# A change to a kernel

A Trainium2 kernel in Tile. Each change is traced through the code before it is run; then its result is given, and at the end why.

## The inputs

From the reference program:

~~~python
D_MODEL = 1024
BATCH = 1
SEQ = 512
DEPTH = 2
GRID_W = 64
CTX_LEN = 256
NORM_EPS = 1e-6
N_MOD = 6
MASK_VALUE = -1e30
POOL_WINDOWS = (2, 4, 8, 16)
N_POOL_GROUPS = len(POOL_WINDOWS)
POOL_GROUP_DIM = D_MODEL // 8
D_POOL = N_POOL_GROUPS * POOL_GROUP_DIM
HEAD_DIM = 64
N_Q_HEADS = D_MODEL // 128
N_KV_HEADS = N_Q_HEADS // 4
GQA_GROUP = N_Q_HEADS // N_KV_HEADS
D_ATTN = N_Q_HEADS * HEAD_DIM
D_KV = N_KV_HEADS * HEAD_DIM
WINDOW = 128
ATTN_BLOCK = 128
ROPE_THETA = 10000.0
ROPE_AXIS_DIM = HEAD_DIM // 2
ROPE_FREQS = ROPE_AXIS_DIM // 2
CHUNK = 128
N_SG_GROUPS = 4
D_SG = D_MODEL // 2
SG_GROUP_DIM = D_SG // N_SG_GROUPS
N_BRANCHES = 3
OFF_Q = D_POOL
OFF_K = OFF_Q + D_ATTN
OFF_V = OFF_K + D_KV
OFF_U = OFF_V + D_KV
OFF_SV = OFF_U + D_SG
OFF_GATE = OFF_SV + D_SG
D_IN = OFF_GATE + N_BRANCHES * D_MODEL
D_FF = -(-8 * D_MODEL // (3 * 256)) * 256
kernel_name = 'hybrid_pool_swa_gmlp_dit'
_drawn_inputs = setup_inputs
def setup_inputs(seed: int = 0) -> dict:
    key = jax.random.key(seed)
    ks = jax.random.split(key, 24)
    f32 = jnp.float32
    def nrm(k, shape, scale):
        return jax.random.normal(k, shape, f32) * scale
    def gain(k, shape):
        return 1.0 + 0.02 * jax.random.normal(k, shape, f32)
    return {
        'x': nrm(ks[0], (BATCH, SEQ, D_MODEL), 1.0),
        'c': nrm(ks[1], (BATCH, D_MODEL), 1.0),
        'ctx': nrm(ks[2], (BATCH, CTX_LEN, D_MODEL), 1.0),
        'c_ctx': nrm(ks[3], (D_MODEL,), 1.0),
        'w_mod': nrm(ks[4], (DEPTH, D_MODEL, N_MOD * D_MODEL), 0.5 * D_MODEL ** -0.5),
        'b_mod': nrm(ks[5], (DEPTH, N_MOD * D_MODEL), 0.02),
        'norm1_gain': gain(ks[6], (DEPTH, D_MODEL)),
        'norm2_gain': gain(ks[7], (DEPTH, D_MODEL)),
        'w_in': nrm(ks[8], (DEPTH, D_MODEL, D_IN), D_MODEL ** -0.5),
        'w_pool': nrm(ks[9], (DEPTH, N_POOL_GROUPS, POOL_GROUP_DIM, POOL_GROUP_DIM), POOL_GROUP_DIM ** -0.5),
        'pool_scale': gain(ks[10], (DEPTH, D_POOL)),
        'attn_sink': nrm(ks[11], (DEPTH, N_Q_HEADS), 0.5),
        'sg_v_gain': gain(ks[12], (DEPTH, D_SG)),
        'w_spatial': nrm(ks[13], (DEPTH, N_SG_GROUPS, CHUNK, CHUNK), CHUNK ** -0.5),
        'b_spatial': gain(ks[14], (DEPTH, N_SG_GROUPS, CHUNK)),
        'w_br_pool': nrm(ks[15], (DEPTH, D_POOL, D_MODEL), D_POOL ** -0.5),
        'w_br_attn': nrm(ks[16], (DEPTH, D_ATTN, D_MODEL), D_ATTN ** -0.5),
        'w_br_sg': nrm(ks[17], (DEPTH, D_SG, D_MODEL), D_SG ** -0.5),
        'w_out': nrm(ks[18], (DEPTH, D_MODEL, D_MODEL), D_MODEL ** -0.5),
        'w_ffn_in': nrm(ks[19], (DEPTH, D_MODEL, 2 * D_FF), D_MODEL ** -0.5),
        'w_ffn_out': nrm(ks[20], (DEPTH, D_FF, D_MODEL), D_FF ** -0.5),
        'final_gain': gain(ks[21], (D_MODEL,)),
    }
def setup_inputs(seed=0):
    import zlib
    import numpy as np
    out = dict(_drawn_inputs(seed))
    spreads = {}
    factors = {'ctx': 3.536,
     'norm1_gain': 7.299,
     'norm2_gain': 6.701,
     'pool_scale': 8.0,
     'attn_sink': 8.0,
     'sg_v_gain': 8.0,
     'b_spatial': 8.0,
     'final_gain': 2.746}
    for name, (base, spread) in spreads.items():
        noise = np.random.default_rng([zlib.crc32(name.encode()), seed]).standard_normal(out[name].shape)
        drawn = base * np.exp(spread * noise) if base else spread * noise
        out[name] = __import__('jax').numpy.asarray(drawn.astype(out[name].dtype))
    for name, factor in factors.items():
        out[name] = (out[name] * factor).astype(out[name].dtype)
    return out
~~~

## The kernel

This version passes the check below. Parts that the changes do not touch are left out, as marked.

~~~python
import math
from contextlib import ExitStack
import concourse.bass as bass
import concourse.tile as tile
from concourse import mybir
from concourse.masks import make_identity
from concourse._compat import with_exitstack
F32 = mybir.dt.float32
F32R = mybir.dt.float32r
BF16 = mybir.dt.bfloat16
AF = mybir.ActivationFunctionType
ALU = mybir.AluOpType
AX = mybir.AxisListType
P = 128
D = 1024
KT = D // P
SEQ = 512
CTX = 256
DEPTH = 2
EPS = 1e-6
GRID_W = 64
HD = 64
NQ = 8
OFF_Q, OFF_K, OFF_V, OFF_U, OFF_SV, OFF_GATE = 512, 1024, 1152, 1280, 1792, 2304
DFF = 2816
NF = DFF // P
FCH = 4
NEG = -1.0e30
class Stream:
    def __init__(self, name, t0, T, r):
        self.name, self.t0, self.T, self.r = name, t0, T, r
        self.NB = T // P
    @property
    def cols(self):
        return slice(self.t0, self.t0 + self.T)
@with_exitstack
def hybrid_dit_kernel(ctx, tc, I, out):
# ... lines 38 to 53 stand in the diff
    NT = CTX + SEQ
# ... lines 55 to 61 stand in the diff
    identb = cst.tile([P, P], BF16, name="identb")
    V.tensor_copy(identb, ident)
    ones = cst.tile([P, P], F32, name="ones")
    V.memset(ones, 1.0)
    half_neg = cst.tile([P, 8], F32, name="half_neg")
    V.memset(half_neg, -0.5)
    maskp = cst.tile([P, P], BF16, name="maskp")
    maskn = cst.tile([P, P], BF16, name="maskn")
    for m, sgn in ((maskp, 1), (maskn, -1)):
        G.memset(m, 0.0)
        G.affine_select(out=m, in_=m, compare_op=ALU.is_ge, fill=NEG, base=0,
                        pattern=[[sgn, P]], channel_multiplier=-sgn)
    cosT = cst.tile([P, SEQ], F32, name="cosT")
    sinT = cst.tile([P, SEQ], F32, name="sinT")
    edge = cst.tile([P, 4, 2, 8], F32, name="edge")
    rowsA = cst.tile([64, P], F32, name="rowsA")
    rowsB = cst.tile([96, P], F32, name="rowsB")
    R_C, R_CC, R_N1, R_N2, R_PS, R_SG = 0, 8, 16, 32, 48, 56
    for r0, src in ((R_C, I["c"].rearrange("b (a p) -> (b a) p", p=P)),
                    (R_CC, I["c_ctx"].rearrange("(a p) -> a p", p=P)),
                    (R_N1, I["norm1_gain"].rearrange("l (a p) -> (l a) p", p=P)),
                    (R_N2, I["norm2_gain"].rearrange("l (a p) -> (l a) p", p=P)),
                    (R_PS, I["pool_scale"].rearrange("l (a p) -> (l a) p", p=P)),
                    (R_SG, I["sg_v_gain"].rearrange("l (a p) -> (l a) p", p=P))):
        n = src.shape[0]
        nc.scalar.dma_start(rowsA[r0:r0 + n, :], src)
    nc.scalar.dma_start(rowsB, I["b_mod"].rearrange("l (a p) -> (l a) p", p=P))
    X = cst.tile([P, KT, NT], F32, name="X")
    ssx = cst.tile([P, NT // P], F32, name="ssx")
    xin = {}
    for s in (SC, SX):
        src = I["ctx"] if s is SC else I["x"]
        for b2 in range(s.T // 256):
            xt = act.tile([P, 2, D], F32, tag="S8", name=f"xin_{s.name}{b2}")
            nc.scalar.dma_start(xt, src[0, b2 * 256:(b2 + 1) * 256, :].rearrange("(b p) d -> p b d", p=P))
            for b in range(2):
                xin[s.t0 // P + b2 * 2 + b] = xt[:, b, :]
    colsA = cst.tile([P, 64], F32, name="colsA")
    colsB = cst.tile([P, 96], F32, name="colsB")
    for rows, cols, n in ((rowsA, colsA, 64), (rowsB, colsB, 96)):
        ps = pmain("ps_rows")
        T_.transpose(ps[:, :n], rows, ident[:n, :n])
        V.tensor_copy(cols, ps[:, :n])
    scv = cst.tile([P, KT, 32], F32, name="scv")
    V.memset(scv, 0.0)
    for r in range(2):
        S.activation(scv[:, :, r], colsA[:, r * 8:r * 8 + 8], AF.Silu)
    sink_b = cst.tile([P, DEPTH * NQ], F32, name="sink_b")
    nsink_b = cst.tile([P, DEPTH * NQ], F32, name="nsink_b")
    for b in range(NT // P):
        junk = act.tile([P, D], F32, tag="S8", name=f"junk{b}")
        S.activation(junk, xin[b], AF.Square, accum_out=ssx[:, b:b + 1])
        for k4 in range(2):
            ps = pmain(f"ps_xt{b}_{k4}")
            for k in range(4):
                T_.transpose(ps[:, k * P:(k + 1) * P], xin[b][:, (k4 * 4 + k) * P:(k4 * 4 + k + 1) * P], ident)
            V.tensor_copy(X[:, k4 * 4:k4 * 4 + 4, b * P:(b + 1) * P], ps.rearrange("p (k t) -> p k t", k=4))
    modv, A1, A2 = {}, {}, {}
    for l in range(DEPTH):
# ... lines 121 to 128 stand in the diff
            mv = raw.rearrange("p (t j c) -> p j t c", j=4, c=32)
# ... lines 130 to 135 stand in the diff
                        mT.rearrange("p (t c) -> p t c", c=32)[:, :, 0:2],
                        colsB[:, l * 48 + q * 16:l * 48 + (q + 1) * 16].unsqueeze(2).to_broadcast([P, 16, 2]),
                        ALU.add)
        if q == 0 or q == 2:
            dst, o, rg = (A1[l], 8, R_N1) if q == 0 else (A2[l], 32, R_N2)
# ... lines 141 to 146 stand in the diff
        S.activation(wh, raw_ap, AF.Copy)
        V.tensor_tensor(wl, raw_ap, wh.bitcast(F32), ALU.subtract)
        return wh, wl
    def units(src, kt, nm):
        n = src.shape[1]
        per = 2048 // kt
        un = 1024 // kt
        for c0 in range(0, n, per):
            w = min(per, n - c0)
            raw = rawp.tile([P, kt, w], F32, tag="raw", name=f"raw_{nm}_{c0}")
            nc.sync.dma_start(raw, src[:, c0:c0 + w].rearrange("(k p) n -> p k n", p=P))
            for u0 in range(0, w, un):
                uw = min(un, w - u0)
                wh, wl = split_unit(raw[:, :, u0:u0 + uw], kt, uw, f"{nm}_{c0}_{u0}")
# ... lines 161 to 173 stand in the diff
                m = min(per, n - a)
                t = act.tile([P, m, T], F32R, tag="S8", name=f"{nm}{x}{a}")
                lst += [t[:, i, :] for i in range(m)]
        return H, L
    def split_act(H, L, src):
        S.activation(H, src, AF.Copy)
        V.tensor_tensor(L, src, H.bitcast(F32), ALU.subtract)
    def act_tile(n, T, nm, dt=F32):
        return act.tile([P, n, T], dt, tag="S8", name=nm)
    def rstd(ss_ap, nb, nm, div):
        v = sml.tile([P, 8], F32, tag="rv", name=f"v_{nm}")[:, :nb]
        V.tensor_scalar(v, ss_ap, 1.0 / div, EPS, ALU.mult, ALU.add)
        rs = sml.tile([P, 8], F32, tag="rs", name=f"rs_{nm}")[:, :nb]
        G.tensor_tensor(rs, v, half_neg[:, :nb], ALU.pow)
        return rs
    def rstd_cols(s, ss, nm):
        rs = rstd(ss, s.NB, nm, D)
        dg = t2(f"dg_{nm}", s.T)
        V.tensor_tensor(dg.rearrange("p (b t) -> p b t", t=P),
                        ident.unsqueeze(1).to_broadcast([P, s.NB, P]),
                        rs.unsqueeze(2).to_broadcast([P, s.NB, P]), ALU.mult)
        ps = pmain(f"ps_rb_{nm}")
        T_.matmul(ps[:, :s.T], ones, dg, start=True, stop=True)
        rb = t2(f"rb_{nm}", s.T)
        V.tensor_copy(rb, ps[:, :s.T])
        return rb
# ... lines 200 to 206 stand in the diff
        H, L = pair_tiles(KT, s.T, nm)
        for k in range(KT):
            t = t2(f"t_{nm}{k}", s.T)
            V.tensor_tensor(t, X[:, k, s.cols], rb, ALU.mult)
# ... lines 211 to 224 stand in the diff
        sw = t2(f"sw_{nm}")
        V.stream_shuffle(sw, ps, shuf)
        G.tensor_tensor(sw, sw, sinT, ALU.mult)
        V.tensor_tensor(dst, ps, cosT, ALU.mult)
        V.tensor_tensor(dst, dst, sw, ALU.add)
# ... lines 230 to 236 stand in the diff
        else:
            S.activation(k, ps, AF.Copy)
        kh = t2(f"kh{l}{s.name}", s.T, F32R)
# ... lines 240 to 259 stand in the diff
            q = t2(f"q{nm}", s.T)
            if rot:
                rope(ps, q, f"q{nm}")
            else:
                S.activation(q, ps, AF.Copy)
# ... lines 265 to 423 stand in the diff
                pg = pmain(f"pg{nm0}{br}{n}")[:, :s.T]
# ... lines 425 to 430 stand in the diff
                    V.scalar_tensor_tensor(yacc[n], tg, 1.0, pb, ALU.add, ALU.mult)
                else:
                    V.scalar_tensor_tensor(tg, tg, 1.0, pb, ALU.add, ALU.mult)
                    if bi == 1:
                        G.tensor_tensor(yacc[n], yacc[n], tg, ALU.add)
                    else:
                        if n % per == 0:
                            for x in range(2):
                                t = act.tile([P, per, s.T], F32R, tag="S8", name=f"yo{nm0}{n}{x}")
                                yo[x].extend(t[:, i, :] for i in range(per))
# ... lines 441 to 513 stand in the diff
    ssf = cst.tile([P, 4, KT], F32, name="ssf")
    def last_tile(s, n):
        ps = pmain(f"ps_yt{n}")
        for b in range(4):
            T_.transpose(ps[:, b * P:(b + 1) * P], X[:, n, CTX + b * P:CTX + (b + 1) * P], ident)
        for b in range(4):
            junk = t2(f"jf{n}{b}", P)
            S.activation(junk, ps[:, b * P:(b + 1) * P], AF.Square, accum_out=ssf[:, b, n:n + 1])
# ... lines 522 to 528 stand in the diff
    for b in range(4):
        y = yt[b // 2][:, b % 2, :]
        if b % 2:
            S.activation(y, y, AF.Copy, scale=rs[:, b:b + 1])
        else:
            V.tensor_scalar(y, y, rs[:, b:b + 1], None, ALU.mult)
        (nc.sync if b % 2 else nc.scalar).dma_start(out[0, b * P:(b + 1) * P, :], y)
_INS = ["x", "c", "ctx", "c_ctx", "w_mod", "b_mod", "norm1_gain", "norm2_gain", "w_in", "w_pool", "pool_scale",
        "attn_sink", "sg_v_gain", "w_spatial", "b_spatial", "w_br_pool", "w_br_attn", "w_br_sg", "w_out",
        "w_ffn_in", "w_ffn_out", "final_gain"]
def _shape_constants():
    import numpy as np
    nf = HD // 4
    inv = np.float32(10000.0) ** (-np.arange(nf, dtype=np.float32) / np.float32(nf))
    t = np.arange(SEQ)
    ang = {0: (t // GRID_W).astype(np.float32)[:, None] * inv[None, :],
           1: (t % GRID_W).astype(np.float32)[:, None] * inv[None, :]}
    cos = np.zeros((P, SEQ), np.float32)
    sin = np.zeros((P, SEQ), np.float32)
    for p in range(P):
        a = ang[(p // 32) % 2][:, p % 16]
        cos[p] = np.cos(a)
        sin[p] = np.sin(a) * (-1.0 if p % 32 < 16 else 1.0)
    edge = np.ones((4, 2, 8), np.float32)
    for g in range(4):
        h = 1 << g
        for j in range(8):
            edge[g, 0, j] = 2 * h / min(2 * h, j + h)
            edge[g, 1, j] = 2 * h / min(2 * h, 8 - j + h)
    return {"cos": cos, "sin": sin, "edge": np.ascontiguousarray(np.broadcast_to(edge.reshape(1, 64), (P, 64)))}
# ... lines 559 to 574 left out
~~~

## The check

Each version is built for the chip and then run in the instruction-level simulator with its race detector on. The run must end, and the outputs must be finite and agree with the reference within bounds. A version can fail by a data race, a semaphore race, a deadlock, NaN or inf, wrong values, a read of memory that it has not written, or a refusal by the build. The simulator fills memory that was never written with NaN and refuses most reads of bytes that still belong to an earlier tile. Tile gives a tile its slot at its first write; tiles of one tag take their slots in the order in which the code first writes them, while other ready work may be reordered; a deadlock over slots is found when the kernel is built.

## Change 1, to the kernel above

~~~diff
--- before.py
+++ after.py
@@ -38,16 +38,14 @@
     nc = tc.nc
     V, S, G, T_ = nc.vector, nc.scalar, nc.gpsimd, nc.tensor
     cst = ctx.enter_context(tc.tile_pool(name="cst", bufs=1))
-    lay = ctx.enter_context(tc.tile_pool(name="lay", bufs=1))
-    rawp = ctx.enter_context(tc.tile_pool(name="rawp", bufs=2))
+    rawp = ctx.enter_context(tc.tile_pool(name="rawp", bufs=5))
     hlp = ctx.enter_context(tc.tile_pool(name="hlp", bufs=3))
     act = ctx.enter_context(tc.tile_pool(name="act", bufs=11))
-    tmp = ctx.enter_context(tc.tile_pool(name="tmp", bufs=6))
+    tmp = ctx.enter_context(tc.tile_pool(name="tmp", bufs=8))
     att = ctx.enter_context(tc.tile_pool(name="att", bufs=2))
     sml = ctx.enter_context(tc.tile_pool(name="sml", bufs=4))
     ps_m = ctx.enter_context(tc.tile_pool(name="ps_m", bufs=3, space=bass.MemoryType.PSUM))
-    ps_s = ctx.enter_context(tc.tile_pool(name="ps_s", bufs=1, space=bass.MemoryType.PSUM))
-    ps_t = ctx.enter_context(tc.tile_pool(name="ps_t", bufs=1, space=bass.MemoryType.PSUM))
+    ps_s = ctx.enter_context(tc.tile_pool(name="ps_s", bufs=2, space=bass.MemoryType.PSUM))
     ps_y = ctx.enter_context(tc.tile_pool(name="ps_y", bufs=1, space=bass.MemoryType.PSUM))
     SC = Stream("c", 0, CTX, 1)
     SX = Stream("x", CTX, SEQ, 0)
@@ -55,7 +53,7 @@
     def pmain(nm):
         return ps_m.tile([P, 512], F32, tag="pm", name=nm)
     def t2(nm, n=512, dt=F32):
-        t = tmp.tile([P, 512], dt, tag="t2", name=nm)
+        t = tmp.tile([P, 528], dt, tag="t2", name=nm)
         return t[:, :n]
     ident = cst.tile([P, P], F32, name="ident")
     make_identity(nc, ident)
@@ -121,15 +119,18 @@
         modv[l] = cst.tile([P, 48, 2], F32, name=f"modv{l}")
         A1[l] = cst.tile([P, KT, 2], F32, name=f"A1_{l}")
         A2[l] = cst.tile([P, KT, 2], F32, name=f"A2_{l}")
-    def emit_mod(l, q):
-        ps = pmain(f"ps_mod{l}{q}")
-        for k in range(KT):
-            raw = rawp.tile([P, 2048], F32, tag="raw", name=f"wm{l}{q}{k}")
-            nc.sync.dma_start(raw, I["w_mod"][l, k * P:(k + 1) * P, q * 2048:(q + 1) * 2048])
-            mv = raw.rearrange("p (t j c) -> p j t c", j=4, c=32)
-            for j in range(4):
-                T_.matmul(ps[32 * j:32 * j + 32, :].rearrange("p (t c) -> p t c", c=32),
-                          scv[:, k, :], mv[:, j], start=(k == 0), stop=(k == KT - 1))
+    def mod_steps(l, q):
+        ps = ps_y.tile([P, 512], F32, tag="py", name=f"ps_mod{l}{q}")
+        for h in range(2):
+            for k in range(KT):
+                raw = rawp.tile([P, 1024], F32, tag="raw", name=f"wm{l}{q}{k}{h}")
+                nc.sync.dma_start(raw, I["w_mod"][l, k * P:(k + 1) * P, q * 2048 + h * 1024:q * 2048 + (h + 1) * 1024])
+                mv = raw.rearrange("p (t j c) -> p j t c", j=4, c=32)
+                for j in range(4):
+                    T_.matmul(ps[32 * j:32 * j + 32, h * 256:(h + 1) * 256].rearrange("p (t c) -> p t c", c=32),
+                              scv[:, k, :], mv[:, j], start=(k == 0), stop=(k == KT - 1))
+                if k % 2:
+                    yield
         mT = t2(f"mT{l}{q}")
         V.transpose(mT, ps)
         V.tensor_tensor(modv[l][:, q * 16:(q + 1) * 16, :],
@@ -141,6 +142,19 @@
             V.scalar_tensor_tensor(dst, modv[l][:, o:o + 8, :], 1.0,
                                    colsA[:, rg + l * 8:rg + l * 8 + 8].unsqueeze(2).to_broadcast([P, 8, 2]),
                                    ALU.add, ALU.mult)
+    class Filler:
+        def __init__(self):
+            self.gens = []
+        def add(self, gen):
+            self.gens.append(gen)
+        def tick(self):
+            for g in list(self.gens):
+                if next(g, self) is self:
+                    self.gens.remove(g)
+        def drain(self):
+            while self.gens:
+                self.tick()
+    fill = Filler()
     def split_unit(raw_ap, kt, n, nm):
         wh = hlp.tile([P, kt, n], F32R, tag="WH", name=f"wh_{nm}")
         wl = hlp.tile([P, kt, n], F32R, tag="WL", name=f"wl_{nm}")
@@ -149,25 +163,27 @@
         return wh, wl
     def units(src, kt, nm):
         n = src.shape[1]
-        per = 2048 // kt
-        un = 1024 // kt
+        per = 1024 // kt // P * P
         for c0 in range(0, n, per):
             w = min(per, n - c0)
             raw = rawp.tile([P, kt, w], F32, tag="raw", name=f"raw_{nm}_{c0}")
             nc.sync.dma_start(raw, src[:, c0:c0 + w].rearrange("(k p) n -> p k n", p=P))
-            for u0 in range(0, w, un):
-                uw = min(un, w - u0)
-                wh, wl = split_unit(raw[:, :, u0:u0 + uw], kt, uw, f"{nm}_{c0}_{u0}")
-                for j in range(0, uw, P):
-                    yield wh[:, :, j:j + P], wl[:, :, j:j + P]
+            wh, wl = split_unit(raw, kt, w, f"{nm}_{c0}")
+            for j in range(0, w, P):
+                yield wh[:, :, j:j + P], wl[:, :, j:j + P]
     def gemm(ps, w, kt, H, L):
-        wh, wl = w
+        gemms([(ps, w)], kt, H, L)
+    def gemms(pw, kt, H, L):
         for k in range(kt):
-            T_.matmul(ps, wh[:, k, :], H[k], start=(k == 0), stop=False)
-            T_.matmul(ps, wh[:, k, :], L[k], start=False, stop=False)
-            T_.matmul(ps, wl[:, k, :], H[k], start=False, stop=(k == kt - 1))
+            for ps, (wh, wl) in pw:
+                T_.matmul(ps, wh[:, k, :], H[k], start=(k == 0), stop=False)
+                T_.matmul(ps, wh[:, k, :], L[k], start=False, stop=False)
+                T_.matmul(ps, wl[:, k, :], H[k], start=False, stop=(k == kt - 1))
     def pair_tiles(n, T, nm):
         per = 2048 // T
+        if 2 * n <= per:
+            t = act.tile([P, 2, n, T], F32R, tag="S8", name=f"{nm}hl")
+            return [t[:, 0, i, :] for i in range(n)], [t[:, 1, i, :] for i in range(n)]
         H, L = [], []
         for lst, x in ((H, "h"), (L, "l")):
             for a in range(0, n, per):
@@ -200,7 +216,8 @@
     def token_ss(s, acc, nm):
         ps = pmain(f"ps_ss_{nm}")
         for b in range(s.NB):
-            T_.matmul(ps[:, b:b + 1], acc[:, b * P:(b + 1) * P], ones[:, 0:1], start=True, stop=True)
+            for i, a in enumerate(acc):
+                T_.matmul(ps[:, b:b + 1], a[:, b * P:(b + 1) * P], ones[:, 0:1], start=(i == 0), stop=(i == len(acc) - 1))
         return ps[:, :s.NB]
     def modulated(s, ss, A, Sh, nm):
         rb = rstd_cols(s, ss, nm)
@@ -211,14 +228,14 @@
             V.tensor_scalar(t, t, A[:, k, s.r:s.r + 1], Sh[:, k, s.r:s.r + 1], ALU.mult, ALU.add)
             split_act(H[k], L[k], t)
         return H, L
-    def add_square(s, k, acc, nm):
-        if k == 0:
-            S.activation(acc, X[:, k, s.cols], AF.Square)
+    def add_square(s, n, acc, nm):
+        q = t2(f"sq_{nm}{n}", s.T)
+        S.activation(q, X[:, n, s.cols], AF.Square)
+        if n == 0 or n == KT - 1:
+            acc.append(q)
         else:
-            q = t2(f"sq_{nm}{k}", s.T)
-            S.activation(q, X[:, k, s.cols], AF.Square)
-            G.tensor_tensor(acc, acc, q, ALU.add)
-    KHL = [cst.tile([P, NT], F32R, name=f"KHL{g}") for g in range(2)]
+            G.tensor_tensor(acc[0], acc[0], q, ALU.add)
+    KK = [cst.tile([P, 2, NT], F32R, name=f"KK{g}") for g in range(2)]
     vtm = cst.tile([P, NT // P, P], F32, name="vtm")
     shuf = [(i + 16) % 32 for i in range(32)]
     def rope(ps, dst, nm):
@@ -230,7 +247,8 @@
     def keys_values(s, l, H, L, rot):
         us = units(I["w_in"][l][:, OFF_K:OFF_U], KT, f"kv{l}{s.name}")
         ps = pmain(f"ps_k{l}{s.name}")[:, :s.T]
-        gemm(ps, next(us), KT, H, L)
+        psv = pmain(f"ps_v{l}{s.name}")[:, :s.T]
+        gemms([(ps, next(us)), (psv, next(us))], KT, H, L)
         k = t2(f"k{l}{s.name}", s.T)
         if rot:
             rope(ps, k, f"k{l}")
@@ -240,20 +258,19 @@
         kl = t2(f"kl{l}{s.name}", s.T, F32R)
         split_act(kh, kl, k)
         for g in range(2):
-            nc.gpsimd.dma_start(KHL[g][0:HD, s.cols], kh[g * HD:(g + 1) * HD, :])
-            nc.gpsimd.dma_start(KHL[g][HD:P, s.cols], kl[g * HD:(g + 1) * HD, :])
-        ps = pmain(f"ps_v{l}{s.name}")[:, :s.T]
-        gemm(ps, next(us), KT, H, L)
+            for d in range(2):
+                for x, src in enumerate((kh, kl)):
+                    nc.gpsimd.dma_start(KK[g][d * HD:(d + 1) * HD, x, s.cols], src[g * HD:(g + 1) * HD, :])
         v = t2(f"v{l}{s.name}", s.T)
-        S.activation(v, ps, AF.Copy)
+        S.activation(v, psv, AF.Copy)
         ps = pmain(f"ps_vt{l}{s.name}")[:, :s.T]
         for b in range(s.NB):
             T_.transpose(ps[:, b * P:(b + 1) * P], v[:, b * P:(b + 1) * P], ident)
         b0 = s.t0 // P
         V.tensor_copy(vtm[:, b0:b0 + s.NB, :], ps.rearrange("p (b d) -> p b d", d=P))
-    def attention(s, l, H, L, rot, YH, YL):
-        us = units(I["w_in"][l][:, OFF_Q:OFF_K], KT, f"q{l}{s.name}")
-        for t in range(4):
+    def queries(s, l, H, L, rot, us, ts):
+        Q = act.tile([P, len(ts), 2, s.T], F32R, tag="S8", name=f"Q{l}{s.name}{ts[0]}")
+        for t in ts:
             nm = f"{l}{s.name}{t}"
             ps = pmain(f"ps_q{nm}")[:, :s.T]
             gemm(ps, next(us), KT, H, L)
@@ -265,159 +282,225 @@
             qh = t2(f"qh{nm}", s.T, F32R)
             ql = t2(f"ql{nm}", s.T, F32R)
             split_act(qh, ql, q)
-            QD = act.tile([P, 2, 2, s.T], F32R, tag="S8", name=f"QD{nm}")
             for i in range(2):
-                for d in range(2):
-                    for x, src in enumerate((qh, ql)):
-                        nc.gpsimd.dma_start(QD[d * HD:(d + 1) * HD, i, x, :], src[i * HD:(i + 1) * HD, :])
-            for b in range(s.NB):
-                py = ps_y.tile([P, 512], F32, tag="py", name=f"py{nm}{b}")
-                for i in range(2):
-                    attn_unit(s, l, 2 * t + i, b, QD[:, i], py[i * HD:(i + 1) * HD, :P], f"{nm}{b}{i}")
-                split_act(YH[t][:, b * P:(b + 1) * P], YL[t][:, b * P:(b + 1) * P], py[:, :P])
-    def attn_unit(s, l, h, b, QD, py, nm):
-        g = h // 4
+                for x, src in enumerate((qh, ql)):
+                    nc.gpsimd.dma_start(Q[x * HD:(x + 1) * HD, t - ts[0], i, :], src[i * HD:(i + 1) * HD, :])
+            yield Q[:, t - ts[0]]
+    def attention(s, l, H, L, rot, YH, YL):
+        us = units(I["w_in"][l][:, OFF_Q:OFF_K], KT, f"q{l}{s.name}")
+        QT = []
+        per = 1024 // s.T
+        first = queries(s, l, H, L, rot, us, list(range(per)))
+        for q in first:
+            QT.append(q)
+            yield
+        work = [(t, b) for t in range(4) for b in range(s.NB)]
+        pys, st1, st2 = {}, None, None
+        pend = None
+        for w in work + [None, None]:
+            if w is not None and w[0] == len(QT):
+                pend = queries(s, l, H, L, rot, us, list(range(per, 4)))
+            while pend is not None:
+                q = next(pend, None)
+                if q is None:
+                    pend = None
+                else:
+                    QT.append(q)
+                    if st2 is not None:
+                        weigh(s, l, st2, pys, YH, YL)
+                    st2 = None if st1 is None else turn(s, st1)
+                    st1 = None
+                    yield
+            if st2 is not None:
+                weigh(s, l, st2, pys, YH, YL)
+            st2 = None if st1 is None else turn(s, st1)
+            st1 = None if w is None else score(s, l, w, QT[w[0]])
+            yield
+    def key_blocks(s, b):
         kb0 = CTX // P
         if s.r == 0:
             lo, hi = max(0, b - 1), min(s.NB - 1, b + 1)
-            blocks = list(range(kb0 + lo, kb0 + hi + 1)) + list(range(kb0))
-            nl = (hi - lo + 1) * P
-        else:
-            lo = hi = 0
-            nl = 0
-            blocks = list(range(kb0))
+            return list(range(kb0 + lo, kb0 + hi + 1)) + list(range(kb0)), lo, hi
+        return list(range(kb0)), 0, -1
+    def score(s, l, w, Q):
+        t, b = w
+        g = t // 2
+        blocks, lo, hi = key_blocks(s, b)
         nk = len(blocks) * P
+        nl = (hi - lo + 1) * P
         st = 512 - nl
-        ps = ps_s.tile([P, 1024], F32, tag="ps", name=f"s{nm}")
-        for x in range(2):
-            lh = QD[:, x, b * P:(b + 1) * P]
-            if nl:
-                T_.matmul(ps[:, st:512], lh, KHL[g][:, CTX + lo * P:CTX + (hi + 1) * P], start=(x == 0), stop=(x == 1))
-                if x == 0:
-                    if lo < b:
-                        T_.matmul(ps[:, st:st + P], identb, maskp, start=False, stop=False)
-                    if hi > b:
-                        T_.matmul(ps[:, 512 - P:512], identb, maskn, start=False, stop=False)
-            T_.matmul(ps[:, 512:512 + CTX], lh, KHL[g][:, 0:CTX], start=(x == 0), stop=(x == 1))
-        sc = ps[:, st:st + nk]
-        sm = sml.tile([P, 8], F32, tag="sm", name=f"sm{nm}")
-        V.tensor_reduce(sm[:, 0:1], sc, AX.X, ALU.max)
-        j = l * NQ + h
-        V.tensor_scalar(sm[:, 1:2], sm[:, 0:1], -(HD ** -0.5), nsink_b[:, j:j + 1], ALU.mult, ALU.min)
-        pr = att.tile([P, 640], F32, tag="pr", name=f"pr{nm}")[:, :nk]
-        S.activation(pr, sc, AF.Exp, bias=sm[:, 1:2], scale=HD ** -0.5, accum_out=sm[:, 2:3])
-        S.activation(sm[:, 3:4], sm[:, 1:2], AF.Exp, bias=sink_b[:, j:j + 1])
-        V.tensor_tensor(sm[:, 4:5], sm[:, 2:3], sm[:, 3:4], ALU.add)
-        V.reciprocal(sm[:, 5:6], sm[:, 4:5])
-        V.tensor_scalar(pr, pr, sm[:, 5:6], None, ALU.mult)
-        pt = ps_t.tile([P, 1024], F32, tag="pt", name=f"pt{nm}")
-        for a in range(len(blocks)):
-            T_.transpose(pt[:, a * P:(a + 1) * P], pr[:, a * P:(a + 1) * P], ident)
-        pT = att.tile([P, 640], F32, tag="pT", name=f"pT{nm}")
-        S.activation(pT[:, :nk], pt[:, :nk], AF.Copy)
+        out = []
+        for i in range(2):
+            nm = f"{l}{s.name}{t}{b}{i}"
+            ps = ps_s.tile([P, 1024], F32, tag="ps", name=f"s{nm}")
+            lh = Q[:, i, b * P:(b + 1) * P]
+            for x in range(2):
+                if nl:
+                    T_.matmul(ps[:, st:512], lh, KK[g][:, x, CTX + lo * P:CTX + (hi + 1) * P], start=(x == 0), stop=(x == 1))
+                    if x == 0:
+                        if lo < b:
+                            T_.matmul(ps[:, st:st + P], identb, maskp, start=False, stop=False)
+                        if hi > b:
+                            T_.matmul(ps[:, 512 - P:512], identb, maskn, start=False, stop=False)
+                T_.matmul(ps[:, 512:512 + CTX], lh, KK[g][:, x, 0:CTX], start=(x == 0), stop=(x == 1))
+            sc = ps[:, st:st + nk]
+            sm = sml.tile([P, 8], F32, tag="sm", name=f"sm{nm}")
+            V.tensor_reduce(sm[:, 0:1], sc, AX.X, ALU.max)
+            j = l * NQ + 2 * t + i
+            V.tensor_scalar(sm[:, 1:2], sm[:, 0:1], -(HD ** -0.5), nsink_b[:, j:j + 1], ALU.mult, ALU.min)
+            pr = att.tile([P, 640], F32, tag="pr", name=f"pr{nm}")[:, :nk]
+            S.activation(pr, sc, AF.Exp, bias=sm[:, 1:2], scale=HD ** -0.5, accum_out=sm[:, 2:3])
+            S.activation(sm[:, 3:4], sm[:, 1:2], AF.Exp, bias=sink_b[:, j:j + 1])
+            V.tensor_tensor(sm[:, 4:5], sm[:, 2:3], sm[:, 3:4], ALU.add)
+            V.reciprocal(sm[:, 5:6], sm[:, 4:5])
+            V.tensor_scalar(pr, pr, sm[:, 5:6], None, ALU.mult)
+            out.append(pr)
+        return w, blocks, out, f"{l}{s.name}{t}{b}"
+    def turn(s, st):
+        w, blocks, prs, nm = st
+        n = len(blocks)
+        pTs = []
+        for i in range(2):
+            pT = att.tile([P, 640], F32, tag="pT", name=f"pT{nm}{i}")
+            for a0 in range(0, n, 4):
+                m = min(4, n - a0)
+                pt = pmain(f"pt{nm}{i}{a0}")
+                for a in range(m):
+                    T_.transpose(pt[:, a * P:(a + 1) * P], prs[i][:, (a0 + a) * P:(a0 + a + 1) * P], ident)
+                if i:
+                    S.activation(pT[:, a0 * P:(a0 + m) * P], pt[:, :m * P], AF.Copy)
+                else:
+                    V.tensor_copy(pT[:, a0 * P:(a0 + m) * P], pt[:, :m * P])
+            pTs.append(pT)
+        return w, blocks, pTs, nm
+    def weigh(s, l, st, pys, YH, YL):
+        (t, b), blocks, pTs, nm = st
+        g = t // 2
+        if b == 0:
+            pys[t] = ps_y.tile([P, 512], F32, tag="py", name=f"py{nm}")
+        py = pys[t]
         for a, kb in enumerate(blocks):
-            T_.matmul(py, vtm[:, kb, g * HD:(g + 1) * HD], pT[:, a * P:(a + 1) * P],
-                      start=(a == 0), stop=(a == len(blocks) - 1))
+            for i in range(2):
+                T_.matmul(py[i * HD:(i + 1) * HD, b * P:(b + 1) * P], vtm[:, kb, g * HD:(g + 1) * HD],
+                          pTs[i][:, a * P:(a + 1) * P], start=(a == 0), stop=(a == len(blocks) - 1))
+        if b == s.NB - 1:
+            split_act(YH[t], YL[t], py[:, :s.T])
     def spatial(s, l, H, L, YH, YL):
         nm0 = f"{l}{s.name}"
-        gu = act_tile(4, s.T, f"gu{nm0}")
-        us = units(I["w_in"][l][:, OFF_U:OFF_SV], KT, f"u{nm0}")
-        for g in range(4):
-            ps = pmain(f"ps_u{nm0}{g}")[:, :s.T]
-            gemm(ps, next(us), KT, H, L)
-            S.activation(gu[:, g, :], ps, AF.Gelu_apprx_tanh)
         gv = act_tile(4, s.T, f"gv{nm0}")
         us = units(I["w_in"][l][:, OFF_SV:OFF_GATE], KT, f"sv{nm0}")
         for g in range(4):
             ps = pmain(f"ps_sv{nm0}{g}")[:, :s.T]
             gemm(ps, next(us), KT, H, L)
             S.activation(gv[:, g, :], ps, AF.Gelu_apprx_tanh)
+        wraw = t2(f"wsr{nm0}").rearrange("p (g r) -> p g r", g=4)
+        nc.gpsimd.dma_start(wraw, I["w_spatial"][l].rearrange("g p r -> p g r"))
+        bsp = t2(f"bsp{nm0}").rearrange("p (g r) -> p g r", g=4)
+        nc.gpsimd.dma_start(bsp, I["b_spatial"][l].rearrange("g p -> (g p)").unsqueeze(0).to_broadcast([P, 512]).rearrange("q (g p) -> q g p", g=4))
+        gu = act_tile(4, s.T, f"gu{nm0}")
         vn = act_tile(s.NB, 512, f"vn{nm0}")
+        wsp = t2(f"wsp{nm0}").rearrange("p (g r) -> p g r", g=4)
         ss = sml.tile([P, 8], F32, tag="rv", name=f"ssv{nm0}")
-        for b in range(s.NB):
-            ps = pmain(f"ps_svt{nm0}{b}")
-            for g in range(4):
-                T_.transpose(ps[:, g * P:(g + 1) * P], gv[:, g, b * P:(b + 1) * P], ident)
-            junk = t2(f"jk{nm0}{b}")
-            S.activation(junk, ps, AF.Square, accum_out=ss[:, b:b + 1])
-            V.tensor_copy(vn[:, b, :], ps)
+        us = units(I["w_in"][l][:, OFF_U:OFF_SV], KT, f"u{nm0}")
+        for g in range(4):
+            ps = pmain(f"ps_u{nm0}{g}")[:, :s.T]
+            gemm(ps, next(us), KT, H, L)
+            S.activation(gu[:, g, :], ps, AF.Gelu_apprx_tanh)
+            if g < s.NB:
+                ps = pmain(f"ps_svt{nm0}{g}")
+                for a in range(4):
+                    T_.transpose(ps[:, a * P:(a + 1) * P], gv[:, a, g * P:(g + 1) * P], ident)
+                junk = t2(f"jk{nm0}{g}")
+                S.activation(junk, ps, AF.Square, accum_out=ss[:, g:g + 1])
+                V.tensor_copy(vn[:, g, :], ps)
+            if g == 0:
+                ps = pmain(f"ps_wsp{nm0}")
+                for a in range(4):
+                    T_.transpose(ps[:, a * P:(a + 1) * P], wraw[:, a, :], ident)
+                V.tensor_copy(wsp, ps.rearrange("p (g r) -> p g r", g=4))
         rs = rstd(ss[:, :s.NB], s.NB, f"sv{nm0}", 512)
         for b in range(s.NB):
             V.tensor_scalar(vn[:, b, :], vn[:, b, :], rs[:, b:b + 1], None, ALU.mult)
+        yield
         for g in range(4):
             ps = pmain(f"ps_sp{nm0}{g}")[:, :s.T]
             for b in range(s.NB):
-                T_.matmul(ps[:, b * P:(b + 1) * P], vn[:, b, g * P:(g + 1) * P], wspT[l][:, g, :], start=True, stop=True)
+                T_.matmul(ps[:, b * P:(b + 1) * P], vn[:, b, g * P:(g + 1) * P], wsp[:, g, :], start=True, stop=True)
             m = t2(f"mx{nm0}{g}", s.T)
             V.scalar_tensor_tensor(m.rearrange("p (b t) -> p b t", t=P), ps.rearrange("p (b t) -> p b t", t=P),
                                    colsA[:, R_SG + l * 4 + g:R_SG + l * 4 + g + 1],
-                                   bsp[l][:, g, :].unsqueeze(1).to_broadcast([P, s.NB, P]), ALU.mult, ALU.add)
+                                   bsp[:, g, :].unsqueeze(1).to_broadcast([P, s.NB, P]), ALU.mult, ALU.add)
             V.tensor_tensor(m, m, gu[:, g, :], ALU.mult)
             split_act(YH[g], YL[g], m)
+        yield
     def pooling(s, l, H, L, YH, YL):
         nm0 = f"{l}{s.name}"
         W = s.T + 16
-        a = act.tile([P, 4, W], F32, tag="S8", name=f"a{nm0}")
-        G.memset(a[:, :, 0:8], 0.0)
-        G.memset(a[:, :, 8 + s.T:], 0.0)
         us = units(I["w_in"][l][:, 0:OFF_Q], KT, f"a{nm0}")
-        for g in range(4):
-            ps = pmain(f"ps_a{nm0}{g}")[:, :s.T]
-            gemm(ps, next(us), KT, H, L)
-            S.activation(a[:, g, 8:8 + s.T], ps, AF.Copy)
-        wsum = act.tile([P, 4, W], F32, tag="S8", name=f"ws{nm0}")
-        src = a
-        for lv in range(4):
-            n = W - (2 << lv) + 1
-            d = 1 << lv
-            G.tensor_tensor(wsum[:, lv:, :n], src[:, lv:, :n], src[:, lv:, d:d + n], ALU.add)
-            src = wsum
-        for g in range(4):
-            hw = 1 << g
-            o = 8 - hw
-            w = wsum[:, g, o:o + s.T]
-            V.tensor_tensor(w[:, 0:8], w[:, 0:8], edge[:, g, 0, :], ALU.mult)
-            V.tensor_tensor(w[:, s.T - 8:], w[:, s.T - 8:], edge[:, g, 1, :], ALU.mult)
-            pl = t2(f"pl{nm0}{g}", s.T)
-            V.scalar_tensor_tensor(pl, w, 1.0 / (2 * hw), a[:, g, 8:8 + s.T], ALU.mult, ALU.subtract)
+        wp = t2(f"wp{nm0}").rearrange("p (g r) -> p g r", g=4)
+        nc.gpsimd.dma_start(wp, I["w_pool"][l].rearrange("g c d -> c g d"))
+        def mix(g, pl):
             ps = pmain(f"ps_pl{nm0}{g}")[:, :s.T]
-            T_.matmul(ps, wpool[l][:, g, :], pl, start=True, stop=True)
+            T_.matmul(ps, wp[:, g, :], pl, start=True, stop=True)
             sc = colsA[:, R_PS + l * 4 + g:R_PS + l * 4 + g + 1]
             S.activation(YH[g], ps, AF.Copy, scale=sc)
             V.scalar_tensor_tensor(YL[g], ps, sc, YH[g].bitcast(F32), ALU.mult, ALU.subtract)
-    def layer_consts(l):
-        wspT[l] = lay.tile([P, 4, P], F32, tag="wsp", name=f"wspT{l}")
-        wpool[l] = lay.tile([P, 4, P], F32, tag="wpool", name=f"wpool{l}")
-        bsp[l] = lay.tile([P, 4, P], F32, tag="bsp", name=f"bsp{l}")
-        w = t2(f"wsp{l}").rearrange("p (g r) -> p g r", g=4)
-        nc.gpsimd.dma_start(w, I["w_spatial"][l].rearrange("g p r -> p g r"))
-        ps = pmain(f"ps_wsp{l}")
+        pend = None
         for g in range(4):
-            T_.transpose(ps[:, g * P:(g + 1) * P], w[:, g, :], ident)
-        V.tensor_copy(wspT[l], ps.rearrange("p (g r) -> p g r", g=4))
-        nc.gpsimd.dma_start(wpool[l], I["w_pool"][l].rearrange("g c d -> c g d"))
-        nc.gpsimd.dma_start(bsp[l], I["b_spatial"][l].rearrange("g p -> (g p)").unsqueeze(0).to_broadcast([P, 512]).rearrange("q (g p) -> q g p", g=4))
-    wspT, wpool, bsp = {}, {}, {}
-    def mixer(s, l, H, L, between=()):
-        between = list(between)
+            a = t2(f"a{nm0}{g}", W)
+            G.memset(a[:, 0:8], 0.0)
+            G.memset(a[:, 8 + s.T:], 0.0)
+            ps = pmain(f"ps_a{nm0}{g}")[:, :s.T]
+            gemm(ps, next(us), KT, H, L)
+            S.activation(a[:, 8:8 + s.T], ps, AF.Copy)
+            w = t2(f"ws{nm0}{g}", W)
+            src = a
+            for lv in range(g + 1):
+                d = 1 << lv
+                n = W - 2 * d + 1
+                G.tensor_tensor(w[:, :n], src[:, :n], src[:, d:d + n], ALU.add)
+                src = w
+            hw = 1 << g
+            w = w[:, 8 - hw:8 - hw + s.T]
+            V.tensor_tensor(w[:, 0:8], w[:, 0:8], edge[:, g, 0, :], ALU.mult)
+            V.tensor_tensor(w[:, s.T - 8:], w[:, s.T - 8:], edge[:, g, 1, :], ALU.mult)
+            V.scalar_tensor_tensor(w, w, 1.0 / (2 * hw), a[:, 8:8 + s.T], ALU.mult, ALU.subtract)
+            if pend is not None:
+                mix(*pend)
+            pend = (g, w)
+            yield
+        yield
+        mix(*pend)
+    def mixer(s, l, H, L, mods=(), then=None):
         nm0 = f"{l}{s.name}"
         rot = s.r == 0
         per = 2048 // s.T
+        keys_values(s, l, H, L, rot)
+        Y = {2: pair_tiles(4, s.T, f"y2{nm0}")}
+        sp = spatial(s, l, H, L, *Y[2])
+        next(sp)
+        Y[1] = pair_tiles(4, s.T, f"y1{nm0}")
+        at = attention(s, l, H, L, rot, *Y[1])
+        for _ in range(per // 2):
+            next(at)
+        next(sp)
+        fill.add(at)
         yo = ([], [])
         yacc = []
         for a in range(0, KT, per):
             t = act.tile([P, per, s.T], F32, tag="S8", name=f"yacc{nm0}{a}")
             yacc += [t[:, i, :] for i in range(per)]
         names = {0: "w_br_pool", 1: "w_br_attn", 2: "w_br_sg"}
-        for bi, br in enumerate((2, 0, 1)):
-            yH, yL = pair_tiles(4, s.T, f"y{br}{nm0}")
-            if br == 2:
-                spatial(s, l, H, L, yH, yL)
-            elif br == 0:
-                pooling(s, l, H, L, yH, yL)
-            else:
-                keys_values(s, l, H, L, rot)
-                attention(s, l, H, L, rot, yH, yL)
+        for bi, br in enumerate((2, 1, 0)):
+            if br == 1:
+                fill.drain()
+                Y[0] = pair_tiles(4, s.T, f"y0{nm0}")
+                fill.add(pooling(s, l, H, L, *Y[0]))
+            if br < 2 and br < len(mods):
+                fill.add(mod_steps(*mods[1 - br] if len(mods) == 2 else mods[0]))
+            if br == 0 and then is not None:
+                then()
+            yH, yL = Y[br]
             gs = units(I["w_in"][l][:, OFF_GATE + br * D:OFF_GATE + (br + 1) * D], KT, f"g{nm0}{br}")
             bs = units(I[names[br]][l], 4, f"b{nm0}{br}")
             for n in range(KT):
@@ -425,6 +508,7 @@
                 gemm(pg, next(gs), KT, H, L)
                 tg = t2(f"tg{nm0}{br}{n}", s.T)
                 S.activation(tg, pg, AF.Tanh, scale=0.5)
+                fill.tick()
                 pb = pmain(f"pb{nm0}{br}{n}")[:, :s.T]
                 gemm(pb, next(bs), 4, yH, yL)
                 if bi == 0:
@@ -441,73 +525,100 @@
                         G.tensor_tensor(tg, yacc[n], tg, ALU.add)
                         S.activation(yo[0][n], tg, AF.Copy, scale=0.5)
                         V.scalar_tensor_tensor(yo[1][n], tg, 0.5, yo[0][n].bitcast(F32), ALU.mult, ALU.subtract)
-            if between:
-                between.pop(0)()
+                fill.tick()
+            if br == 1:
+                fill.drain()
+        fill.drain()
         us = units(I["w_out"][l], KT, f"wo{nm0}")
-        acc = sml.tile([P, 512], F32, tag=f"acc{s.name}", bufs=1, name=f"acc{nm0}")[:, :s.T]
+        acc = []
         for n in range(KT):
             ps = pmain(f"po{nm0}{n}")[:, :s.T]
             gemm(ps, next(us), KT, *yo)
             V.scalar_tensor_tensor(X[:, n, s.cols], ps, modv[l][:, 16 + n, s.r:s.r + 1], X[:, n, s.cols], ALU.mult, ALU.add)
             add_square(s, n, acc, f"m{nm0}")
         return acc
-    def ffn(streams, l, hs, last, on_tile):
-        j0 = 0
+    def ffn(streams, l, hs, on_tile, mods=()):
         fi, fo = I["w_ffn_in"][l], I["w_ffn_out"][l]
-        while j0 < NF:
-            m = min(FCH, NF - j0)
-            fin = j0 + m == NF
-            A = {s.name: pair_tiles(m, s.T, f"f{l}{s.name}{j0}") for s in streams}
-            gu = units(fi[:, j0 * P:(j0 + m) * P], KT, f"fg{l}{j0}")
-            uu = units(fi[:, DFF + j0 * P:DFF + (j0 + m) * P], KT, f"fu{l}{j0}")
-            for j in range(m):
-                wg, wu = next(gu), next(uu)
-                sg = {}
-                for s in streams:
-                    ps = pmain(f"pfg{l}{s.name}{j0}{j}")[:, :s.T]
-                    gemm(ps, wg, KT, *hs[s.name])
-                    sg[s.name] = t2(f"sg{l}{s.name}{j0}{j}", s.T)
-                    S.activation(sg[s.name], ps, AF.Silu)
-                for s in streams:
-                    ps = pmain(f"pfu{l}{s.name}{j0}{j}")[:, :s.T]
-                    gemm(ps, wu, KT, *hs[s.name])
-                    t = sg[s.name]
-                    V.tensor_tensor(t, t, ps, ALU.mult)
-                    split_act(A[s.name][0][j], A[s.name][1][j], t)
-            ou = units(fo[j0 * P:(j0 + m) * P, :], m, f"fo{l}{j0}") if 2048 % m == 0 and m in (1, 2, 4, 8) else None
-            for n in range(KT):
-                w = next(ou)
-                for s in streams:
-                    ps = pmain(f"pfo{l}{s.name}{j0}{n}")[:, :s.T]
-                    gemm(ps, w, m, *A[s.name])
-                    V.scalar_tensor_tensor(X[:, n, s.cols], ps, modv[l][:, 40 + n, s.r:s.r + 1], X[:, n, s.cols],
-                                           ALU.mult, ALU.add)
-                    if fin:
-                        on_tile(s, n)
-            j0 += m
-    emit_mod(0, 0)
+        TT = sum(s.T for s in streams)
+        two = 2 * 2 * TT <= 2048
+        A, hold = [], []
+        for m in mods:
+            fill.add(m)
+        def chunk(c0):
+            m = min(FCH, NF - c0)
+            fin = c0 + m == NF
+            ou = units(fo[c0 * P:(c0 + m) * P, :], m, f"fo{l}{c0}")
+            def one(s, n, w):
+                ps = pmain(f"pfo{l}{s.name}{c0}{n}")[:, :s.T]
+                gemm(ps, w, m, [A[c0 + j][s.name][0] for j in range(m)], [A[c0 + j][s.name][1] for j in range(m)])
+                V.scalar_tensor_tensor(X[:, n, s.cols], ps, modv[l][:, 40 + n, s.r:s.r + 1], X[:, n, s.cols],
+                                       ALU.mult, ALU.add)
+                if fin:
+                    on_tile(s, n)
+            if fin:
+                ws = [next(ou) for _ in range(KT)]
+                for s in reversed(streams):
+                    for n in range(KT):
+                        one(s, n, ws[n])
+            else:
+                for n in range(KT):
+                    w = next(ou)
+                    for s in streams:
+                        one(s, n, w)
+                    if n % 2:
+                        fill.tick()
+        gu = uu = None
+        for j in range(NF):
+            if j % FCH == 0:
+                w = min(FCH, NF - j) * P
+                gu = units(fi[:, j * P:j * P + w], KT, f"fg{l}{j}")
+                uu = units(fi[:, DFF + j * P:DFF + j * P + w], KT, f"fu{l}{j}")
+            if j % 2 == 0 or not two:
+                hold = act.tile([P, 2 if two else 1, 2, TT], F32R, tag="S8", name=f"fa{l}{j}")
+            o, a = 0, {}
+            for s in streams:
+                a[s.name] = [hold[:, j % 2 if two else 0, x, o:o + s.T] for x in range(2)]
+                o += s.T
+            A.append(a)
+            wg, wu = next(gu), next(uu)
+            for s in streams:
+                psg = pmain(f"pfg{l}{s.name}{j}")[:, :s.T]
+                psu = pmain(f"pfu{l}{s.name}{j}")[:, :s.T]
+                if j == 0:
+                    gemms([(psg, wg), (psu, wu)], KT, *hs[s.name])
+                else:
+                    gemm(psg, wg, KT, *hs[s.name])
+                t = t2(f"sg{l}{s.name}{j}", s.T)
+                S.activation(t, psg, AF.Silu)
+                if j:
+                    gemm(psu, wu, KT, *hs[s.name])
+                V.tensor_tensor(t, t, psu, ALU.mult)
+                split_act(*a[s.name], t)
+            if j % FCH == 0 and j:
+                chunk(j - FCH)
+        chunk(NF - (NF % FCH or FCH))
+    fill.add(mod_steps(0, 0))
+    fill.drain()
     nc.gpsimd.dma_start(sink_b, I["attn_sink"].rearrange("l h -> (l h)").unsqueeze(0).to_broadcast([P, DEPTH * NQ]))
     V.tensor_scalar(nsink_b, sink_b, -1.0, None, ALU.mult)
     nc.gpsimd.dma_start(cosT, I["cos"])
     nc.gpsimd.dma_start(sinT, I["sin"])
     nc.gpsimd.dma_start(edge, I["edge"].rearrange("p (g e j) -> p g e j", g=4, e=2))
-    layer_consts(0)
-    hc = modulated(SC, ssx[:, 0:2], A1[0], modv[0][:, 0:8, :], "n1c0")
-    accc = mixer(SC, 0, *hc, between=[lambda: emit_mod(0, 1)])
-    hx = modulated(SX, ssx[:, 2:6], A1[0], modv[0][:, 0:8, :], "n1x0")
-    hc2 = None
-    accx = mixer(SX, 0, *hx, between=[lambda: emit_mod(0, 2)])
-    hc2 = modulated(SC, token_ss(SC, accc, "n2c0"), A2[0], modv[0][:, 24:32, :], "n2c0")
-    hx2 = modulated(SX, token_ss(SX, accx, "n2x0"), A2[0], modv[0][:, 24:32, :], "n2x0")
-    emit_mod(1, 0)
-    layer_consts(1)
-    accs = {s.name: sml.tile([P, 512], F32, tag=f"acc{s.name}", bufs=1, name=f"accf{s.name}")[:, :s.T] for s in (SC, SX)}
-    ffn([SC, SX], 0, {"c": hc2, "x": hx2}, False, lambda s, n: add_square(s, n, accs[s.name], f"f0{s.name}"))
-    hc = modulated(SC, token_ss(SC, accs["c"], "n1c1"), A1[1], modv[1][:, 0:8, :], "n1c1")
-    keys_values(SC, 1, *hc, False)
-    hx = modulated(SX, token_ss(SX, accs["x"], "n1x1"), A1[1], modv[1][:, 0:8, :], "n1x1")
-    accx = mixer(SX, 1, *hx, between=[lambda: emit_mod(1, 1), lambda: emit_mod(1, 2)])
-    hx2 = modulated(SX, token_ss(SX, accx, "n2x1"), A2[1], modv[1][:, 24:32, :], "n2x1")
+    hs = {}
+    def enter(s, l, key, ss, A, Sh):
+        hs[key] = modulated(s, ss, A[l], modv[l][:, Sh:Sh + 8, :], f"{key}{l}")
+    enter(SC, 0, "c", ssx[:, 0:2], A1, 0)
+    accc = mixer(SC, 0, *hs["c"], mods=[(0, 1)], then=lambda: enter(SX, 0, "x", ssx[:, 2:6], A1, 0))
+    accx = mixer(SX, 0, *hs["x"], mods=[(0, 2)])
+    enter(SC, 0, "c", token_ss(SC, accc, "n2c0"), A2, 24)
+    enter(SX, 0, "x", token_ss(SX, accx, "n2x0"), A2, 24)
+    accs = {"c": [], "x": []}
+    ffn([SC, SX], 0, hs, lambda s, n: add_square(s, n, accs[s.name], f"f0{s.name}"), mods=[mod_steps(1, 0)])
+    enter(SX, 1, "x", token_ss(SX, accs["x"], "n1x1"), A1, 0)
+    enter(SC, 1, "c", token_ss(SC, accs["c"], "n1c1"), A1, 0)
+    keys_values(SC, 1, *hs["c"], False)
+    accx = mixer(SX, 1, *hs["x"], mods=[(1, 1), (1, 2)])
+    enter(SX, 1, "x", token_ss(SX, accx, "n2x1"), A2, 24)
     yt = [act.tile([P, 2, D], F32, tag="S8", name=f"yt{i}") for i in range(2)]
     fg = act.tile([P, D], F32, tag="S8", name="fg")
     nc.gpsimd.dma_start(fg, I["final_gain"].unsqueeze(0).to_broadcast([P, D]))
@@ -522,7 +633,7 @@
         for b2 in range(2):
             V.tensor_tensor(yt[b2][:, :, n * P:(n + 1) * P], ps[:, b2 * 256:(b2 + 1) * 256].rearrange("p (b t) -> p b t", t=P),
                             fg[:, n * P:(n + 1) * P].unsqueeze(1).to_broadcast([P, 2, P]), ALU.mult)
-    ffn([SX], 1, {"x": hx2}, True, last_tile)
+    ffn([SX], 1, hs, last_tile)
     sst = sml.tile([P, 8], F32, tag="rv", name="sst")[:, :4]
     V.tensor_reduce(sst, ssf, AX.X, ALU.add)
     rs = rstd(sst, 4, "fin", D)
~~~

### Trace

1. Hunks in diff order.
 - Pools: `lay` and `ps_t` go; `rawp` 2→5, `tmp` 6→8, `ps_s` 1→2; `act` stays at 11.
 - `t2` tiles widen to 528 columns.
 - `emit_mod` becomes generator `mod_steps`, with 1024-column raw tiles and a bank of tag `py`. `Filler` is added.
 - `units` uses one split per raw tile. `gemms` interleaves banks. `pair_tiles` may pack H and L into one S8 tile.
 - `token_ss` and `add_square` use a list of t2 tiles. `KHL` becomes `KK` [P,2,NT].
 - `queries`, `score`, `turn` and `weigh` form a pipelined attention.
 - `spatial` and `pooling` become generators and load their own weights. `mixer` and `ffn` are reordered. `enter` refills `hs`.

2. Space, in bytes per partition.
 - `cst` small tiles: ident 512, identb 256, ones 512, half_neg 32, masks 512, cosT and sinT 4096, edge 256, rows 1024, ssx 32, colsA 256, colsB 384, scv 1024, sinks 128, modv 768, A1/A2 256, ssf 128.
 - `cst` large tiles: X 24576, KK 12288, vtm 3072. `cst` totals 50112.
 - raw 5×4096=20480; WH and WL 24576; S8 11×8192=90112; t2 8×2112=16896; att 10240; sml 3 tags×4×32=384.
 - The sum is 212800. The Trainium skill's SBUF page gives 224 KiB less 16 KiB of scratch, 212992. It fits with under 200 bytes left. The margin is thin, since a small builder reservation is not visible.
 - S8 really is 8192: the old 528-wide, four-group pooling tiles are gone, and Q, yacc, hold and the pair tiles are each at most 8192.

3. PSUM: pm takes 3 banks, ps 2×2, py 1, so 8. It fits exactly.

4. `mod_steps`: output columns `h*256..` hold t=0..7 of half h, and raw starts at `q*2048 + h*1024`, so global t is h*8+t as before. Does the `start` of h=1 spoil h=0? It clears bits over bank × quadrant, not data, as the skill's PSUM page states, and h=0 is already complete in program order. Closed.

5. Is `py` contended? `weigh` holds one for t while `mod_steps` holds one over many ticks. Mods are added at br==1 only after `fill.drain()`, which ends attention, and the br==1 mod drains before br==0. FFN has no attention. At most one is live.

6. Does `weigh` keep its groups apart? i=0 writes partitions 0-63 and i=1 writes 64-127, different quadrants. Block b finishes before b+1 starts, and the next `start` leaves its data. The read comes at `b == s.NB - 1`. In `score`, the local group sits at st..511 in bank 0 and context in bank 1; context queries give hi=-1, so nl=0 and st=512. `token_ss` completes each column before the next start. Closed.

7. Score arithmetic: Q holds qh on rows 0-63 and ql on 64-127, while KK holds kh twice at x=0 and kl twice at x=1. The sum is (qh+ql)(kh+kl), as before. g=t//2 equals (2t+i)//4. The eight DMAs cover both halves and both x for the stream's columns. Context columns for layer 1 are written by `keys_values(SC, 1, ...)` before the mixer.

8. Attention order for SX: two `next(at)` calls give t=0,1. At w=(2,0) `len(QT)` is 2, so `pend` starts. Its loop first turns the scores of (1,3), then weighs them. On each ordinary trip `weigh` reads the old pT pair before `turn` writes two new ones, and `turn` reads pr before `score` writes two. Two slots suffice for each tag. The two trailing None entries flush the pipeline. For SC all four queries come from `first`, and `per // 2` is 4 calls.

9. S8 slots, SX mixer: could 12 be needed?
 - During spatial: hx 4, gv, gu, vn = 7. Q gives 8; then gv is dead and Y2 (2) makes 9.
 - During br 2: hx 4, Y2 2, yacc 2, Y1 2, Q 1 = 11. The second Q is first written after `score` of (1,3), the last read of the first Q, so they do not overlap.
 - During br 1: hx 4, yacc 2, Y1 2, Y0 2 = 10.
 - During br 0 at n=4: hx 4, the second yacc tile, Y0 2, yo 4 = 11; the first yacc tile was last read at n=3.
 - SC with `then`: hc 2, Y0 1, yacc 1, hx 4, yo 2 = 10.

10. S8 slots, ffn layer 0: hs takes 2+4. TT is 768, so `two` is false and each j has its own tile. At j=4 the tiles for 0..4 live before `chunk(0)`: 6+5=11. At j=20 `chunk(16)` runs; the last call is chunk(20), with m=2. Layer 1: x 4, fg 1, at most 3 hold tiles, yt 2 = 10. With first writes in code order and every release earlier in the code, no cycle forms.

11. t2 slots (8): `accc` keeps 2 through the SX mixer. First queries: accc 2, bsp, wsp, q, qh, ql = 7; sw is dead before qh. Br 1 ticks: accc 2, tg, wp, pending w, a, w = 7. The final ffn chunk: two per stream plus one q. Closed.

12. WH/WL (3): a bs unit lasts two n trips while gs and tick units are consumed at once, giving 2. FFN holds wg and wu, 2. The `ws` list of eight comes from kt=2, per=512, so two units. Raw tiles die at their split. pm (3): `keys_values` holds two, `ffn` two, and pg is read before the tick.

13. Pooling: group g runs levels 0..g with n = W-2d+1. Reads end at W-d+1, which is the previous level's written length. The window starts at 8-hw and ends within T+17-2hw, since hw≤8. Both margins of `a` are memset. No unwritten byte is read. No GpSimd operand is in PSUM.

14. Modulation timing: `modv[16+n]` is read after `fill.drain()`. (0,2) completes in SX's mixer, before A2 is read. (1,0) needs 9 ticks and the ffn chunks give 5×4=20. `spatial` reads wraw, wsp and bsp after their writes. `hs["x"]` for layer 0 is set by `then` before `mixer(SX, ...)` is called.

15. Names: `enter` reuses "c0" and "x0" for a second tile. Tags are explicit, and names do not select slots. The kernel above already gives two tiles the name `ps_rows` and passes.

16. Weighing: no data, value or slot fault was found. The riskiest access is the second Q tile, in br 2, which reaches exactly 11 live S8 tiles; it closes on `st1 = None if w is None else score(...)` having read the first Q one trip earlier. The residual risk is a build refusal from the thin margin. The forecast is a pass.

Verdict before the run: it passes the check (chance of passing: 80 in 100).

### Result

The version passed the check.

## Why change 1 passed

A near version deadlocked:

~~~text
DeadlockException: Deadlock detected!
Tile raw_b0c1_0_1685 (needed by I-1686, InstDMACopy from kernel.py::169) is waiting for a slot of tag 'raw' of pool 'rawp' (bufs=2); all of that tag's slots are held by raw_a0c_0_1648, raw_g0c1_0_1610.
If the tiles on a line above must be live at the same time, raise bufs= for their tag or give some of them another tag.
  line 683, in kernel: with tile.TileContext(nc) as tc:
~~~

From that version to this one (the hunks that bear on the fault; one other is left out):

~~~diff
--- before.py
+++ after.py
@@ -39,5 +39,5 @@
     V, S, G, T_ = nc.vector, nc.scalar, nc.gpsimd, nc.tensor
     cst = ctx.enter_context(tc.tile_pool(name="cst", bufs=1))
-    rawp = ctx.enter_context(tc.tile_pool(name="rawp", bufs=2))
+    rawp = ctx.enter_context(tc.tile_pool(name="rawp", bufs=5))
     hlp = ctx.enter_context(tc.tile_pool(name="hlp", bufs=3))
     act = ctx.enter_context(tc.tile_pool(name="act", bufs=11))
@@ -162,15 +164,12 @@
     def units(src, kt, nm):
         n = src.shape[1]
-        per = 2048 // kt
-        un = 1024 // kt
+        per = 1024 // kt // P * P
         for c0 in range(0, n, per):
             w = min(per, n - c0)
             raw = rawp.tile([P, kt, w], F32, tag="raw", name=f"raw_{nm}_{c0}")
             nc.sync.dma_start(raw, src[:, c0:c0 + w].rearrange("(k p) n -> p k n", p=P))
-            for u0 in range(0, w, un):
-                uw = min(un, w - u0)
-                wh, wl = split_unit(raw[:, :, u0:u0 + uw], kt, uw, f"{nm}_{c0}_{u0}")
-                for j in range(0, uw, P):
-                    yield wh[:, :, j:j + P], wl[:, :, j:j + P]
+            wh, wl = split_unit(raw, kt, w, f"{nm}_{c0}")
+            for j in range(0, w, P):
+                yield wh[:, :, j:j + P], wl[:, :, j:j + P]
     def gemm(ps, w, kt, H, L):
         gemms([(ps, w)], kt, H, L)
~~~

The easiest place to break is the branch loop of `mixer`, where three weight generators are suspended together. On the first trip of br 1, `next(gs)` runs, `fill.tick()` starts pooling's `us`, then `next(bs)` needs its own raw tile.

In the near version a kt=8 raw tile was 256 columns wide and split 128 at a time. After one `next`, `raw_g0c1_0` and `raw_a0c_0` each still owed a second split. Those reads come only at n=1 and at a later tick, after `raw_b0c1_0` in the code. With `bufs=2` the slots were full, exactly the holders the message names.

Now `per = 1024 // kt // P * P` and `wh, wl = split_unit(raw, kt, w, ...)` read the whole raw tile before the first `yield`. No suspended generator keeps a raw slot; `mod_steps` also reads its tile before yielding. The split order removes the cycle. `bufs=5` adds prefetch room, and five tiles fit because they halved to 4096 bytes. Either change alone was not run.

The kernel before change 1 had the lazy split and two slots, but ran pooling to completion before the loop, so only gs and bs held slots.

The deciding rule, from the message and the stated checker behaviour: with all of a tag's slots held, a tile waits until one holder's last use, read or write, is done, and at least one of these last uses must not itself have to wait for that tile.

On a chip. No chip run of this version is shown, and a pass in the simulator leaves that open.

The trace in hindsight. The forecast was right. Step 12 closes the real risk with "Raw tiles die at their split", though it never walks the three suspended generators across `fill.tick()`, and step 16 names the second Q tile as riskiest instead. Recounted: 212800 bytes in step 2 with under 200 left, 8 PSUM banks, 11 live S8 tiles in both the SX mixer and layer 0 of `ffn`, 9 ticks needed against 20 given. The pass settles an open doubt for this build: the thin margin held. The repeated names of step 15 were accepted too. No step rested on a left-out line.

To carry over. When work is interleaved through generators that share a tile tag, count the tiles each suspended generator still has to read or write at every yield, and compare that with `bufs` at the next first write of the tag. Finishing all reads and writes of a tile before the yield takes that generator out of the count.
